# A change to a kernel

A Trainium2 kernel in raw Bass. Each change is traced through the code before it is run; then its result is given, and at the end why.

## The inputs

From the reference program:

~~~python
D_MODEL = 1024
BATCH = 1
SEQ = 512
DEPTH = 2
CHUNK = 64
N_MIXERS = 2
N_A = (DEPTH + 1) // 2
N_B = DEPTH // 2
D_RNN = D_MODEL
RG_BLOCKS = 4
RG_BW = D_RNN // RG_BLOCKS
CONV_W = 4
RG_C = 8.0
SB_HEADS = 16
SB_HEAD_DIM = D_MODEL // SB_HEADS
Q_BLOCK = 128
D_FF = int(math.ceil(8 * D_MODEL / 3 / 256) * 256)
RMS_EPS = 1e-6
GRID_W = 64
HEAD_DIM = 64
BLOCK = 128
A_HEADS = 8
A_KV = 2
B_HEADS = 8
B_KV = 2
WINDOW = 128
C_HEADS = 16
NA_ROWS = 8
NA_COLS = 16
MEM_LEN = 256
M_HEADS = 4
M_HEAD_DIM = 128
MEM_W = M_HEADS * M_HEAD_DIM
REL_BUCKETS = 32
REL_MAX_DIST = 128
ROPE_THETA = 10000.0
EPS = 1e-6
MIX_EVEN = A_HEADS * HEAD_DIM + B_HEADS * HEAD_DIM + MEM_W
MIX_ODD = C_HEADS * HEAD_DIM + MEM_W
SPLIT_EVEN = [A_HEADS * HEAD_DIM, A_KV * HEAD_DIM, A_KV * HEAD_DIM,
              B_HEADS * HEAD_DIM, B_KV * HEAD_DIM, B_KV * HEAD_DIM,
              MEM_W, MIX_EVEN]
IN_EVEN = sum(SPLIT_EVEN)
IN_ODD = sum(SPLIT_ODD)
N_EVEN = (DEPTH + 1) // 2
def setup_inputs(seed=0):
    out = dict(first_inputs(seed))
    for name, value in second_inputs(seed + 1).items():
        if name != "x":
            out[name + "_2"] = value
    return out
def setup_inputs(seed=0):
    import zlib
    import numpy as np
    out = dict(_drawn_inputs(seed))
    spreads = {}
    factors = {'norm_mix_g': 3.058,
     'norm_ffn_g': 2.798,
     'a_b_r': 8.0,
     'a_b_i': 8.0,
     'final_g': 2.829,
     'norm_gain_2': 5.211,
     'mem_norm_gain_2': 8.0,
     'q_norm_a_2': 8.0,
     'k_norm_a_2': 8.0,
     'sink_b_2': 8.0,
     'rel_bias_2': 3.503}
    for name, (base, spread) in spreads.items():
        noise = np.random.default_rng([zlib.crc32(name.encode()), seed]).standard_normal(out[name].shape)
        drawn = base * np.exp(spread * noise) if base else spread * noise
        out[name] = __import__('jax').numpy.asarray(drawn.astype(out[name].dtype))
    for name, factor in factors.items():
        out[name] = (out[name] * factor).astype(out[name].dtype)
    return out
~~~

## The kernel

This version passes the check below. Parts that the changes do not touch are left out, as marked.

~~~python
import math
from contextlib import ExitStack
import numpy as np
import concourse.bass as bass
from concourse import mybir
ACT = mybir.ActivationFunctionType
ALU = mybir.AluOpType
AX = mybir.AxisListType
F32 = mybir.dt.float32
F32R = mybir.dt.float32r
P = 128
S = 512
D = 1024
KD = D // P
# ... lines 15 to 18 left out
MEM = 256
RB = 4
# ... lines 21 to 25 left out
BW = 384
VEC = {}
_at = 0
for _name, _n in (("mix0", 8), ("mix1", 8), ("ffn0", 8), ("ffn1", 8), ("final", 8), ("even", 8), ("odd", 8),
                  ("memg", 8), ("final2", 8), ("conv_w", 32), ("conv_b", 8), ("b_r", 8), ("b_i", 8),
                  ("lam", 8), ("qn", 1), ("kn", 1), ("sink", 8), ("eps", 1)):
    VEC[_name] = _at
    _at += _n
NVEC = _at
STREAM = [("mem", 8, 16), ("rg_in", 8, 16), ("rg_out", 8, 8),
          ("gu0a", 8, 2 * FFA), ("down0a", FFA, 8), ("gu0b", 8, 2 * FFB), ("down0b", FFB, 8),
          ("sb_qkv", 8, 24), ("sb_out", 8, 8),
          ("gu1a", 8, 2 * FFA), ("down1a", FFA, 8), ("gu1b", 8, 2 * FFB), ("down1b", FFB, 8),
          ("even_in", 8, 28), ("even_out", MIXC, 8), ("odd_in", 8, 40), ("odd_out", MIXC, 8)]
UNIT0, KC = {}, []
for _name, _k, _n in STREAM:
# ... lines 42 to 47 stand in the diff
def wait(eng, sem, value):
    if not isinstance(value, int) or value > 0:
        eng.wait_ge(sem, value)
STICK, GQA, WIN, MEMA, NBR = "stick", "gqa", "win", "mem", "nbr"
# ... lines 52 to 64 left out
NORMS = {n: i for i, n in enumerate(("mem", "mix0", "ffn0", "mix1", "ffn1", "final", "even", "odd", "final2"))}
SQUARES = {n: 8 * (i if i < NORMS["even"] else i - 1) for n, i in NORMS.items()}
ROOTS = {n: max(0, MEM // P + (S // P) * (i - 1)) for n, i in NORMS.items()}
SPLITS = {n: 8 * i for i, n in enumerate(("mem", "mix0", "ffn0", "mix1", "ffn1", "even", "odd"))}
SCALES = {n: i + 1 for i, n in enumerate(SPLITS)}
OUT_BANK = {n: 4 if n.startswith("down") else 0 for n in X0}
# ... lines 71 to 92 left out
def program(nc, a):
    with ExitStack() as ctx:
        def sb(name, shape, dt=F32):
            return ctx.enter_context(nc.sbuf_tensor(name, shape, dt))
        def sem(name):
            return ctx.enter_context(nc.semaphore(name))
        def dram(name, shape):
            return nc.dram_tensor(name, shape, F32, kind="Internal").ap()
        X = sb("X", [P, KD, S])
        Hh = sb("Hh", [P, KD, S], F32R)
        Hl = sb("Hl", [P, KD, S], F32R)
# ... lines 104 to 108 left out
        vec = sb("vec", [P, NVEC])
        ident = sb("ident", [P, P])
        ones = sb("ones", [P, P])
        sq = sb("sq", [P, 2, S])
        acc = sb("acc", [P, S])
        rstd = sb("rstd", [P, S])
        warm = sb("warm", [P, 1])
        root_col = sb("root_col", [P, 2, 8])
        gs = sb("gs", [P, 2 * S + 4])
        rt = sb("rt", [P, S])
        rm = sb("rm", [P, S])
# ... lines 120 to 124 left out
        stat = sb("stat", [P, 5, 8])
        nsink = stat[:, 0, :]
        scr = sb("scr", [P, 12800])
        gx, sg = gs[:, 0:S], gs[:, S:2 * S]
# ... lines 129 to 135 stand in the diff
        ga, gt, ge, hs, yr = part(4104, 2, S), part(5128, 2, S), part(6152, 2, S), part(7176, 2, S), part(8200, 2, S)
        wri = scr[:, 9224:10248].rearrange("p (g k n) -> p g k n", g=2, k=2)
        a2, lt = part(10248, 2, S), part(11272, 8, 8)
        QT, KT, VT, Vn = part(0, 2, S), part(1024, 2, S), part(2048, 2, S), part(3072, 2, S)
        Pb = part(4096, 4, S)
        PT = part(6144, 2, 4 * S)
        KT2 = part(10240, 2, S)
        ropes = part(11264, 2, S)
        rope_c, rope_s = ropes[:, 0, :], ropes[:, 1, :]
        beta = [scr[:, 10240:11264], sq.rearrange("p a b -> p (a b)")]
        keep = [scr[:, 11264:12288], ht.rearrange("p a b -> p (a b)")]
# ... lines 147 to 154 left out
        yt, xr, rf = acc, gx, rm
        ps = [ctx.enter_context(nc.psum_tensor(f"ps{i}", [P, S], F32)) for i in range(2)]
        sc, tr = (ctx.enter_context(nc.psum_tensor(n, [P, 2, S], F32)) for n in ("sc", "tr"))
        ps += [sc[:, 0, :], sc[:, 1, :], tr[:, 0, :], tr[:, 1, :]]
        ps += [ctx.enter_context(nc.psum_tensor(f"ps{i}", [P, S], F32)) for i in range(6, 8)]
        d_memk, d_memv = dram("d_memk", (2, P, 4, MEM)), dram("d_memv", (2, P, 2, S))
        d_rel = dram("d_rel", (8, S))
        w_in = [sem("w_in0"), sem("w_in1")]
# ... lines 163 to 169 stand in the diff
        sg_ok, sg2_ok, acc2_ok = sem("sg_ok"), sem("sg2_ok"), sem("acc2_ok")
        prod_ok = sem("prod_ok")
        hh_ok, h_ok, r_ok = sem("hh_ok"), sem("h_ok"), sem("r_ok")
        xr_ok, gfe_ok, th_ok = sem("xr_ok"), sem("gfe_ok"), sem("th_ok")
        s_gate, gs_ok, qs_ok = sem("s_gate"), sem("gs_ok"), sem("qs_ok")
        x_ok, xf_ok = sem("x_ok"), sem("xf_ok")
        s_silu, s_prod = sem("s_silu"), sem("s_prod")
        yh_ok, y_ok = sem("yh_ok"), sem("y_ok")
        lam_e, lam_ok, dv = sem("lam_e"), sem("lam_ok"), sem("dv")
        xe_ok, ge_ok, xc_ok, ri_mm = sem("xe_ok"), sem("ge_ok"), sem("xc_ok"), sem("ri_mm")
        ri_ok, at_ok, m2_ok, mult_ok = sem("ri_ok"), sem("at_ok"), sem("m2_ok"), sem("mult_ok")
        yr_ok, wri_in, a_ok, pad_ok = sem("yr_ok"), sem("wri_in"), sem("a_ok"), sem("pad_ok")
        t_s, t_nm, t_e, t_p, t_t, t_pt = (sem(n) for n in ("t_s", "t_nm", "t_e", "t_p", "t_t", "t_pt"))
        t_in, t_nr = sem("t_in"), sem("t_nr")
        t_av = sem("t_av")
        v_tp, v_ok = sem("v_tp"), sem("v_ok")
        sb_ok, yt_ok = sem("sb_ok"), sem("yt_ok")
        one_ok = sem("one_ok")
        qa_ms, qa_std, qa_rc, qa_rs, qa_bc, qa_qn, qa_sw, qa_t, q_ok = (
            sem(n) for n in ("qa_ms", "qa_std", "qa_rc", "qa_rs", "qa_bc", "qa_qn", "qa_sw", "qa_t", "q_ok"))
        ka_own, kb_ok, rf_ok, ns_ok = sem("ka_own"), sem("kb_ok"), sem("rf_ok"), sem("ns_ok")
        rel_mm, rel_ok, rel_st = sem("rel_mm"), sem("rel_ok"), sem("rel_st")
        ew_in, en_in = [sem("ew_in0"), sem("ew_in1")], [sem("en_in0"), sem("en_in1")]
        em_ok = sem("em_ok")
        m_st = [sem(f"m_st{i}") for i in range(4)]
        m_in, fin = sem("m_in"), sem("fin")
        block = ctx.enter_context(nc.Block())
        def v_col(name, i=0):
            return vec[:, VEC[name] + i:VEC[name] + i + 1]
        @block.sync
        def _(sp):
# ... lines 201 to 234 stand in the diff
                else:
                    pool.wait_ge(taken, i + 1)
                if is_v:
                    dst, src = d_memv[layer, :, :, m * P:(m + 1) * P], memO[:, i % 4, :].rearrange("p (c d) -> p c d", c=2)
# ... lines 239 to 247 stand in the diff
            for dst, src in ((onehot, "onehot"), (rel, "rel"), (band, "band")):
                pool.dma_start(dst, a[src]).then_inc(rel_in, 16)
            pool.wait_ge(rel_ok, 1)
            pool.dma_start(d_rel, relv).then_inc(rel_st, 16)
            pool.wait_ge(rel_st, 16)
            pool.wait_ge(q_ok, 5)
            for i in range(4):
                if i >= 2:
                    pool.wait_ge(sb_ok, 8 * (i - 1))
                for h in range(2):
                    row = bass.AP(d_rel.tensor, (2 * i + h) * S, [[1, P], [1, BW]])
                    pool.dma_start(Ew[:, 2 * (i % 2) + h, :], row).then_inc(ew_in[i % 2], 16)
            def load_mem(layer, seg, n_v):
                pool.wait_ge(t_s, STEP0[seg])
                pool.wait_ge(v_ok, n_v)
# ... lines 263 to 272 left out
            def mask_bias(i, hp, par):
# ... lines 274 to 276 left out
                for lo, hi, off in ((16, 48, 0), (0, 48, 32), (0, 32, 80)):
                    w = hi - lo
                    n = w // 16
                    pool.tensor_tensor(Em[par][hp][:, 8 * off:8 * (off + w)].rearrange("p (n k c) -> p n k c", n=n, k=8),
                                       e3[:, :, lo:hi].rearrange("p k (n c) -> p n k c", n=n),
                                       nmask[:, off:off + w].rearrange("p (n c) -> p n c", n=n).unsqueeze(2)
                                       .to_broadcast([P, n, 8, 16]), ALU.add).then_inc(em_ok, 1)
# ... lines 284 to 294 left out
            pool.wait_ge(acc_ok, SQUARES["odd"] + KD)
# ... lines 296 to 301 left out
        def _(pe):
# ... lines 303 to 307 left out
            def unit(u, slot, bank, kc=KD, rh=Hh, rl=Hl, n=S, ready=None, after=None):
                pe.wait_ge(w_lo, u + 1)
                for k in range(kc):
                    if ready:
                        pe.wait_ge(ready[0], ready[1] + k + 1)
                    mm = products(slot, bank, k, kc, rh, rl, n)
                    if k == kc - 1:
                        mm.then_inc(w_used, 1)
                    if after and k in after:
                        after[k]()
            def first_units(u, banks, norm):
                if norm in AFTER:
                    pe.wait_ge(x_ok, X0[AFTER[norm]] + 7)
                unit(u, 0, banks[0], ready=(h_ok, SPLITS[norm]), after={6: lambda: mean_square(norm, later=True)})
                if norm in AFTER:
                    pe.wait_ge(x_ok, X0[AFTER[norm]] + 8)
                unit(u + 1, 1, banks[1], after={3: lambda: spread(norm)})
# ... lines 325 to 331 stand in the diff
                if not later:
                    spread(name, n)
            def spread(name, n=S, diag=rstd, bank=ps[6]):
                for c in range(n // P):
                    pe.wait_ge(rs_ok, ROOTS[name] + c + 1)
                    mm = pe.matmul(bank[:, c * P:(c + 1) * P], ones[:, :], diag[:, c * P:(c + 1) * P],
                                   start=True, stop=True)
                mm.then_inc(bc_ok, 1)
            def out_proj(name, kc, ybase):
                u0, x0, b0 = UNIT0[name], X0[name], OUT_BANK[name]
# ... lines 342 to 345 left out
                with pe.Fori(1, 4) as it:
                    for m in range(2):
                        pe.wait_ge(x_ok, 2 * it + (x0 + m - 1))
                        unit(2 * it + (u0 + m), m, ps[b0 + m], kc, Yh, Yl)
            def begin(name, m, k0, k1):
                u, kc = UNIT0[name] + m, OUT_KC[name]
                if k0 == 0:
                    pe.wait_ge(w_lo, u + 1)
                for k in range(k0, k1):
                    pe.wait_ge(y_ok, OUT_Y[name] + k + 1)
                    mm = products(m, ps[m], k, kc, Yh, Yl, S)
                    if k == kc - 1:
                        mm.then_inc(w_used, 1)
            def ffn_in(name, chunks, p0, ready):
                u0 = UNIT0[name]
# ... lines 361 to 373 left out
            def transpose_v(vt, n, bank=ps[7]):
                for c in range(n):
                    mm = pe.transpose(bank[:, c * P:(c + 1) * P], vt[:, c * P:(c + 1) * P], ident[:, :])
                mm.then_inc(v_tp, 1)
# ... lines 378 to 419 left out
            def values_pair(kind, g, par, o, grp, v_need):
                pe.wait_ge(t_pt, g + 1)
                pe.wait_ge(v_ok, v_need)
# ... lines 423 to 432 left out
            def pump(j, nu, u0, t0, slot0):
                for x in range(j * nu, (j + 1) * nu):
                    q, k = x // 8, x % 8
                    if k == 0:
                        pe.wait_ge(w_lo, u0 + (q + 1))
                        pe.wait_ge(taken, t0 + (q - 1))
                    mm = products((slot0 + q) % 2, ps[(slot0 + q) % 2], k, KD, Hh, Hl, S)
                    if k == 7:
                        mm.then_inc(w_used, 1)
            def plain_units(name, first, n):
# ... lines 443 to 474 stand in the diff
                                       start=(k == 0), stop=(k == 1))
                    mm.then_inc(ri_mm, 1)
            for n in range(RB):
                for q in range(4):
                    if q < 2:
                        wait(pe, xe_ok, 2 * n + q - 1)
# ... lines 481 to 493 stand in the diff
            def ffn(layer):
                p0 = 22 * layer
                ffn_in(f"gu{layer}a", FFA, p0, f"ffn{layer}")
                out_proj(f"down{layer}a", FFA, Y0[f"ffn{layer}"])
# ... lines 498 to 500 left out
            def pairs8(seg, kind, name, nu, nv0):
                g0, o0, ub, tb = STEP0[seg], OUT0[seg], UNIT0[name], TAKEN0[name]
                pe.wait_ge(taken, tb)
                first_units(ub, ps, "mix1" if kind == STICK else "odd")
                plain_units(name, 2, 1)
                def pair(i, par, first, last):
# ... lines 507 to 510 left out
                    for t in range(4):
                        g = 8 * i + (g0 + 2 * t)
                        if t == 0:
                            pe.wait_ge(taken, nu * i + (tb + 2))
                        scores(kind, g, par, t, first=first and t == 0)
                        pumped(2 * t)
                        if t == 0:
                            pe.wait_ge(taken, nu * i + (tb + 3))
                            wait(pe, v_ok, i + nv0)
# ... lines 520 to 543 left out
            def end_pair(kind, g, o, grp, v_need, name, first_q):
                pe.wait_ge(taken, TAKEN0[name] + first_q - 1)
# ... lines 546 to 667 left out
        def _(act):
            def split(u, slot, kc):
                if kc == 0:
                    return
                act.wait_ge(w_in[slot], 8 * (u - slot) + 16)
                wait(act, w_used, u - 1)
                act.activation(Wh[:, slot, 0:kc * P], Wr[:, slot, 0:kc * P], ACT.Copy).then_inc(w_hi, 1)
            def square(norm, m, src, n=S):
                wait(act, acc_ok, SQUARES[norm] + m - 1)
                act.activation(sq[:, m % 2, 0:n], src, ACT.Square).then_inc(sq_ok, 1)
            def root(norm, n=S):
                act.wait_ge(ms_ok, NORMS[norm] + 1)
                act.activation(root_col[:, 0, 0:n // P], ps[6][:, 0:n // P], ACT.Sqrt, bias=v_col("eps"),
                               scale=1.0 / D).then_inc(std_ok, 1)
            def row_scale(norm, dst=rt, bank=ps[6], n=S):
                act.wait_ge(bc_ok, NORMS[norm] + 1)
                act.activation(dst[:, 0:n], bank[:, 0:n], ACT.Copy).then_inc(r_ok, 1)
            def chunk_hi(dst, src, gain):
                act.activation(dst, src, ACT.Copy, scale=gain).then_inc(hh_ok, 1)
            def out_proj(name, norm):
                u0, x0 = UNIT0[name], X0[name]
# ... lines 689 to 703 left out
            def ffn_in(name, chunks, p0, ybase, begun=False):
                u0 = UNIT0[name]
# ... lines 706 to 756 left out
            def mem_exps(seg, g, j):
                act.wait_ge(t_nm, NM0[seg] + (g - STEP0[seg]) + 1)
                wait(act, t_t, g - 3)
                act.activation(Pb[:, j % 4, 0:MEM], sc[:, j % 2, 0:MEM], ACT.Exp, bias=stat[:, 1, j:j + 1],
                               scale=P ** -0.5, accum_out=stat[:, 2, j:j + 1]).then_inc(t_e, 1)
            def mem_copy_t(g, j):
                b = j % 4
                act.wait_ge(t_t, g + 1)
                act.activation(PT[:, j // 4, :].rearrange("p (c q) -> p c q", c=4)[:, 0:2, b * P:(b + 1) * P],
                               tr[:, j % 2, 0:MEM].rearrange("p (c q) -> p c q", c=2), ACT.Copy).then_inc(t_pt, 1)
            def y_hi(o, chunk):
                act.wait_ge(yt_ok, o + 1)
                act.activation(Yh[:, chunk, :], yt[:, :], ACT.Copy).then_inc(yh_ok, 1)
            def copy_v(nv, par, bank=ps[7]):
                act.wait_ge(v_tp, nv)
# ... lines 772 to 818 stand in the diff
                act.activation(a2, ga, ACT.Square).then_inc(at_ok, 1)
            def rg_root(n):
                act.wait_ge(m2_ok, n + 1)
                act.activation(gt, gt, ACT.Sqrt).then_inc(mult_ok, 1)
            for n in range(RB):
                for q in range(2):
                    split(u0 + 4 * n + q + 2, q, KD)
                if n:
                    rg_decay(n - 1)
                    rg_root(n - 1)
                split(u0 + 4 * n + 4, 0, kc_of(u0 + 4 * n + 4))
                if n:
                    rg_hi(n - 1)
                for t in range(4):
# ... lines 833 to 846 stand in the diff
            def take(tag, t, o=0):
                if tag == "gate":
                    act.wait_ge(taken, t)
                    wait(act, yt_ok, o)
                    act.activation(sg[:, :], gx[:, :], ACT.Tanh).then_inc(th_ok, 1)
                elif tag in ("ka", "qa"):
                    act.wait_ge(taken, t)
                    act.activation(sq[:, 0, :], sq[:, 1, :], ACT.Square).then_inc(qs_ok, 1)
            def pairs8(seg, kind, name, nu, nv0, tags, y0):
                g0, o0, ub, tb = STEP0[seg], OUT0[seg], UNIT0[name], TAKEN0[name]
# ... lines 857 to 860 left out
                if kind == NBR:
                    act.activation(rf[:, :], ps[6][:, :], ACT.Copy, scale=DH ** -0.5).then_inc(rf_ok, 1)
                split(ub + 3, 1, KD)
                def pair(i, par, first, last):
                    n_pump = (0 if kind == STICK else 1) if last else nu
                    def pumped(j):
                        if last and kind == STICK and j == 0:
                            split(ub + 25, 1, KD)
                        for q in range(n_pump):
                            slot = (nu * par + 3 + q) % 2
# ... lines 871 to 893 left out
            def mem_heads(seg, name, first_q, y0):
# ... lines 895 to 900 left out
                for i in range(2):
                    for j in range(8):
# ... lines 903 to 912 left out
                        for q in range(2):
                            u = ub + first_q + 4 + 2 * i + q
                            if 4 * q == j:
                                split(u + 1, (u + 1) % 2, kc_of(u + 1))
                            if 4 * q + 3 == j:
                                take("gate", TAKEN0[name] + first_q + 4 + 2 * i + q + 1, o0 + 2 * i + q)
                split(u + 2, u % 2, kc_of(u + 2))
# ... lines 920 to 925 stand in the diff
            ffn(1, "final")
            root("final")
            act.wait_ge(prod_ok, 2)
            act.activation(root_col[:, 0, 4:8], root_col[:, 0, 4:8], ACT.Sqrt, bias=v_col("eps"), scale=1.0 / D)\
                .then_inc(std_ok, 1)
            def head_root(r):
                act.wait_ge(qa_ms, r + 1)
                act.activation(root_col[:, 0, :], ps[7][:, 0:8], ACT.Sqrt, bias=v_col("eps")).then_inc(qa_std, 1)
            ub, tb = UNIT0["even_in"], TAKEN0["even_in"]
# ... lines 935 to 952 left out
            for i in range(8):
# ... lines 954 to 963 left out
                for t in range(4):
# ... lines 965 to 979 left out
                    if i == 0 and t == 1:
                        act.wait_ge(taken, tb + 4)
# ... lines 982 to 996 left out
        def _(dve):
            def split(u, slot, kc):
                if kc == 0:
                    return
                dve.wait_ge(w_hi, u + 1)
                w = slice(0, kc * P)
                dve.tensor_tensor(Wl[:, slot, w], Wr[:, slot, w], Wh[:, slot, w].bitcast(F32), ALU.subtract).then_inc(w_lo, 1)
            def add_square(norm, m, n=S):
                base = SQUARES[norm] + m
                dve.wait_ge(sq_ok, base + 1)
                if m == 0:
                    dve.tensor_copy(acc[:, 0:n], sq[:, 0, 0:n]).then_inc(acc_ok, 1)
                else:
                    dve.wait_ge(acc_ok, base)
                    dve.tensor_tensor(acc[:, 0:n], acc[:, 0:n], sq[:, m % 2, 0:n], ALU.add).then_inc(acc_ok, 1)
# ... lines 1012 to 1018 left out
            def inverse_root(norm, n=S):
                dve.wait_ge(std_ok, NORMS[norm] + 1)
                dve.reciprocal(root_col[:, 1, 0:n // P], root_col[:, 0, 0:n // P]).then_inc(rc_ok, 1)
                dve.wait_ge(rc_ok, NORMS[norm] + 1)
                for c in range(n // P):
                    dve.tensor_scalar(rstd[:, c * P:(c + 1) * P], ident[:, :], root_col[:, 1, c:c + 1], None, ALU.mult)\
                        .then_inc(rs_ok, 1)
            def chunk_lo(dst, src, gain, hi, count):
                dve.wait_ge(hh_ok, count)
                dve.scalar_tensor_tensor(dst, src, gain, hi.bitcast(F32), ALU.mult, ALU.subtract).then_inc(h_ok, 1)
# ... lines 1029 to 1042 left out
            def out_proj(name, nrm):
                u0, x0, b0 = UNIT0[name], X0[name], OUT_BANK[name]
# ... lines 1045 to 1062 left out
            def ffn_in(name, chunks, p0, y0, begun=False):
                u0 = UNIT0[name]
# ... lines 1065 to 1129 left out
            def after_exp(kind, g, t):
# ... lines 1131 to 1137 left out
                if kind == WIN:
                    dve.tensor_tensor(stat[:, 2, two], stat[:, 2, two], stat[:, 4, two], ALU.add).then_inc(t_nr, 2)
                    dve.wait_ge(t_nr, inner + 2)
                dve.reciprocal(stat[:, 3, two], stat[:, 2, two]).then_inc(t_nr, 2)
# ... lines 1142 to 1145 left out
            def mem_before_exp(seg, g, j):
                inner = IN0[seg] + (g - STEP0[seg])
                dve.wait_ge(t_s, g + 1)
                dve.tensor_reduce(stat[:, 0, j:j + 1], sc[:, j % 2, 0:MEM], AX.X, ALU.max).then_inc(t_in, 1)
                dve.wait_ge(t_in, inner + 1)
                dve.tensor_scalar(stat[:, 1, j:j + 1], stat[:, 0, j:j + 1], -P ** -0.5, None, ALU.mult).then_inc(t_nm, 1)
            def mem_after_exp(seg, g, j):
                inner = NRM0[seg] + (g - STEP0[seg])
                dve.wait_ge(t_e, g + 1)
                dve.reciprocal(stat[:, 3, j:j + 1], stat[:, 2, j:j + 1]).then_inc(t_nr, 1)
# ... lines 1156 to 1158 left out
            def mixed(kind, heads_done, gate_t, y_done):
                dve.wait_ge(t_av, heads_done)
                wait(dve, y_ok, y_done)
                if gate_t is not None:
                    dve.wait_ge(th_ok, y_done + (1 - Y0["even"]))
                    dve.scalar_tensor_tensor(sg[:, :], sg[:, :], 1.0, gx[:, :], ALU.add, ALU.mult).then_inc(sg_ok, 1)
# ... lines 1165 to 1175 left out
                else:
                    dve.tensor_tensor(yt[:, :], ps[6][:, :], sg[:, :], ALU.mult).then_inc(yt_ok, 1)
            def y_lo(chunk, count):
                dve.wait_ge(yh_ok, count)
# ... lines 1180 to 1210 stand in the diff
                ins.then_inc(dv, 1)
# ... lines 1212 to 1230 stand in the diff
            u0 = UNIT0["rg_in"]
            dve.wait_ge(r_ok, SCALES["mix0"])
            def conv(n, q):
                dve.wait_ge(w_used, u0 + 4 * n + q + 1)
                dve.tensor_tensor(xp[:, q, 3:3 + S], ps[q][:, :], rt[:, :], ALU.mult).then_inc(xe_ok, 1)
# ... lines 1236 to 1238 left out
                link(dve.tensor_scalar(xc[:, q, :], xp[:, q, 3:3 + S], v_col("conv_w", 24 + c), v_col("conv_b", c),
                                       ALU.mult, ALU.add))
                for tap in (2, 1, 0):
                    ins = dve.scalar_tensor_tensor(xc[:, q, :], xp[:, q, tap:tap + S], v_col("conv_w", 8 * tap + c),
                                                   xc[:, q, :], ALU.mult, ALU.add)
                    if tap:
                        link(ins)
                ins.then_inc(xc_ok, 1)
            def rg_lo(n):
                for q in range(2):
                    c = 2 * n + q
                    dve.wait_ge(yh_ok, c + 1)
                    dve.tensor_tensor(Yl[:, c, :], yr[:, q, :], Yh[:, c, :].bitcast(F32), ALU.subtract).then_inc(y_ok, 1)
# ... lines 1252 to 1260 stand in the diff
                    link(dve.tensor_tensor_scan(hs[:, q, :], ga[:, q, :], gt[:, q, :], 0.0, ALU.mult, ALU.add))
# ... lines 1262 to 1267 stand in the diff
                    conv(n, q)
# ... lines 1269 to 1288 stand in the diff
            def take(tag, u, slot, par=0, prior=0):
                dve.wait_ge(w_used, u + 1)
                bank = ps[slot][:, :]
                if tag == "gate":
                    wait(dve, sg_ok, prior)
                    dve.scalar_tensor_tensor(gx[:, :], bank, 0.5, rt[:, :], ALU.mult, ALU.mult).then_inc(taken, 1)
                elif tag in ("q", "k", "v"):
                    dst = {"q": QT, "k": KT, "v": VT}[tag][:, par, :]
                    dve.tensor_tensor(dst, bank, rt[:, :], ALU.mult).then_inc(taken, 1)
                elif tag == "qw":
                    dve.scalar_tensor_tensor(QT[:, par, :].rearrange("p (b q) -> p b q", b=4),
                                             bank.rearrange("p (b q) -> p b q", b=4)[:, :, ::-1], DH ** -0.5,
                                             rt[:, :].rearrange("p (b q) -> p b q", b=4)[:, :, ::-1],
                                             ALU.mult, ALU.mult).then_inc(taken, 1)
                elif tag in ("kn", "vn"):
                    dve.tensor_tensor((KT if tag == "kn" else VT)[:, par, :].rearrange("p (g r c) -> p g r c", g=4, r=GR),
                                      bank.rearrange("p (r g c) -> p g r c", g=4, r=GR),
                                      rt[:, :].rearrange("p (r g c) -> p g r c", g=4, r=GR), ALU.mult).then_inc(taken, 1)
                elif tag == "qn":
                    dve.tensor_tensor(QT[:, par, :].rearrange("p (g r c) -> p g r c", g=4, r=GR),
                                      bank.rearrange("p (r g c) -> p g r c", g=4, r=GR)[:, :, ::-1, ::-1],
                                      rf[:, :].rearrange("p (r g c) -> p g r c", g=4, r=GR)[:, :, ::-1, ::-1],
                                      ALU.mult).then_inc(taken, 1)
                elif tag == "kb":
# ... lines 1313 to 1315 left out
                    ins.then_inc(taken, 1)
                elif tag in ("ka", "qa"):
                    wait(dve, qa_qn, prior)
                    dve.tensor_tensor(sq[:, 1, :], bank, rt[:, :], ALU.mult).then_inc(taken, 1)
            def pairs8(seg, kind, name, nu, y0, tags):
# ... lines 1321 to 1324 left out
                dve.wait_ge(r_ok, SCALES[norm])
# ... lines 1326 to 1331 left out
                def pair(i, par, first, last):
                    n_pump = (0 if kind == STICK else 1) if last else nu
                    def pumped(j):
                        if last and kind == STICK and j == 0:
                            split(ub + 25, 1, KD)
                        for q in range(n_pump):
                            slot = (nu * par + 3 + q) % 2
# ... lines 1339 to 1513 left out
def tables():
# ... lines 1515 to 1523 left out
    pos = np.arange(S)
# ... lines 1525 to 1545 left out
def kernel(**inputs):
# ... lines 1547 to 1557 left out
    mem = [units(x["w_mem_kv_2"][layer]) for layer in range(2)]
# ... lines 1559 to 1585 left out
    vec = {"mix0": cols(x["norm_mix_g"][0]), "mix1": cols(x["norm_mix_g"][1]), "ffn0": cols(x["norm_ffn_g"][0]),
# ... lines 1587 to 1606 left out
~~~

## The check

Each version is built for the chip and then run in the instruction-level simulator with its race detector on. The run must end, and the outputs must be finite and agree with the reference within bounds. A version can fail by a data race, a semaphore race, a deadlock, NaN or inf, wrong values, a read of memory that it has not written, or a refusal by the build. The simulator fills memory that was never written with NaN and refuses most reads of bytes that still belong to an earlier tile.

## Change 1, to the kernel above

~~~diff
--- before.py
+++ after.py
@@ -42,6 +42,8 @@
     UNIT0[_name] = len(KC)
     KC += [_k] * _n
 NUNITS = len(KC)
+HEAD = list(range(12)) + list(range(16, 32)) + list(range(12, 16))
+UNIT0["rg_in"], MEM_LAST = 12, 28
 assert all(n % 2 == 0 for _, _, n in STREAM)
 def kc_of(u):
     return KC[u] if u < NUNITS else 0
@@ -129,7 +131,8 @@
         blk_mean, swap, below = consts[:, 0, :], consts[:, 1, :], consts[:, 2, :]
         def part(off, n, w):
             return scr[:, off:off + n * w].rearrange("p (n w) -> p n w", n=n)
-        memX, memV, memO = part(0, KD, MEM), part(2048, 2, MEM), part(2560, 4, MEM)
+        memX, memO = part(0, KD, MEM), part(11336, 4, MEM)
+        memV = [scr[:, 12360:12360 + MEM], rm[:, MEM:2 * MEM]]
         memHh = Yh[:, 8:12, :].rearrange("p a b -> p (a b)").rearrange("p (m s) -> p m s", s=MEM)
         memHl = Yl[:, 8:12, :].rearrange("p a b -> p (a b)").rearrange("p (m s) -> p m s", s=MEM)
         xp, xc, gr, gi = part(0, 2, 516), part(1032, 2, S), part(2056, 2, S), part(3080, 2, S)
@@ -163,7 +166,7 @@
         w_hi, w_lo = sem("w_hi"), sem("w_lo")
         w_used = sem("w_used")
         taken = sem("taken")
-        mem_in = sem("mem_in")
+        mem_in, v_in = [sem("mem_in0"), sem("mem_in1")], sem("v_in")
         c_in, x_in, rope_in, rel_in = sem("c_in"), sem("x_in"), sem("rope_in"), sem("rel_in")
         sq_ok, acc_ok = sem("sq_ok"), sem("acc_ok")
         ms_ok, std_ok, rc_ok, rs_ok, bc_ok = (sem(n) for n in ("ms_ok", "std_ok", "rc_ok", "rs_ok", "bc_ok"))
@@ -201,34 +204,38 @@
             def load(u, slot, src):
                 wait(sp, w_lo, u - 1)
                 sp.dma_start(Wr[:, slot, 0:src.shape[1]], src).then_inc(w_in[slot], 16)
-            sp.dma_start(memX, a["mem"]).then_inc(mem_in, 16)
+            sp.dma_start(vec[:, :], a["vec"]).then_inc(v_in, 16)
+            for pos, row in enumerate(HEAD):
+                load(pos, pos % 2, a["w8"][row])
+                if pos == 1:
+                    for half in range(2):
+                        ms = slice(4 * half, 4 * half + 4)
+                        sp.dma_start(memX[:, ms, :], a["mem"][:, ms, :]).then_inc(mem_in[half], 16)
+                    sp.dma_start(X[:, :, :], a["x"]).then_inc(x_in, 16)
             row0 = {}
             for name, kc, n in STREAM:
                 u0, w, row = UNIT0[name], a[f"w{kc}"], row0.get(kc, 0)
                 row0[kc] = row + n
+                if name in ("mem", "rg_in"):
+                    continue
                 if name == "even_in":
                     for j in range(n):
                         load(u0 + j, j % 2, w[row + EVEN_ROWS[j]])
                     continue
-                peel = 2 if u0 == 0 else 0
-                for j in range(peel):
-                    load(j, j, w[j])
-                if u0 == 0:
-                    sp.dma_start(X[:, :, :], a["x"]).then_inc(x_in, 16)
-                with sp.Fori(0, (n - peel) // 2) as it:
+                with sp.Fori(0, n // 2) as it:
                     for slot in range(2):
-                        load(2 * it + (u0 + peel + slot), slot, w[2 * it + (row + peel + slot)])
+                        load(2 * it + (u0 + slot), slot, w[2 * it + (row + slot)])
             for m in range(KD):
                 sp.wait_ge(xf_ok, 8 + m + 1)
                 sp.dma_start(a["out"][m], X[:, m, :]).then_inc(fin, 16)
             sp.wait_ge(fin, 16 * KD)
         @block.gpsimd
         def _(pool):
-            for dst, src in ((vec[:, :], "vec"), (ident[:, :], "ident"), (ones[:, :], "ones"),
+            for dst, src in ((ident[:, :], "ident"), (ones[:, :], "ones"),
                              (consts[:, :, :], "consts"), (tri_free[:, :], "tri_free"), (nmask[:, :], "nmask")):
                 pool.dma_start(dst, a[src]).then_inc(c_in, 16)
             pool.dma_start(scr[:, 9224:10248], a["wri"][0]).then_inc(wri_in, 16)
-            for i in range(16):
+            def store_mem(i):
                 layer, is_v, m = i // 8, (i // 4) % 2, i % 4
                 if is_v:
                     pool.wait_ge(v_ok, i - 3 if i < 8 else i - 7)
@@ -239,9 +246,18 @@
                 else:
                     dst, src = d_memk[layer, :, m, :], memO[:, i % 4, :]
                 pool.dma_start(dst, src).then_inc(m_st[i % 4], 16)
+            for i in range(12):
+                m = i - 3
+                if 1 <= m < KD:
+                    pool.wait_ge(sq_ok, SQUARES["mix0"] + m + 1)
+                    pool.wait_ge(acc_ok, SQUARES["mix0"] + m)
+                    pool.tensor_tensor(acc[:, :], acc[:, :], sq[:, m % 2, :], ALU.add).then_inc(acc_ok, 1)
+                store_mem(i)
             for n in range(1, RB):
                 pool.wait_ge(ri_mm, 4 * n)
                 pool.dma_start(scr[:, 9224:10248], a["wri"][n]).then_inc(wri_in, 16)
+            for i in range(12, 16):
+                store_mem(i)
             pool.wait_ge(t_p, STEP0["gqa"])
             pool.wait_ge(t_av, STEP0["gqa"] // 4)
             pool.dma_start(ropes, a["rope"]).then_inc(rope_in, 16)
@@ -325,7 +341,7 @@
             def mean_square(name, n=S, later=False):
                 pe.wait_ge(acc_ok, SQUARES[name] + 8)
                 if NORMS[name] == 0:
-                    pe.wait_ge(c_in, 6 * 16)
+                    pe.wait_ge(c_in, 5 * 16)
                 for c in range(n // P):
                     mm = pe.matmul(ps[6][:, c:c + 1], acc[:, c * P:(c + 1) * P], ones[:, 0:1], start=True, stop=True)
                 mm.then_inc(ms_ok, 1)
@@ -443,32 +459,26 @@
                 for q in range(first, first + n):
                     pe.wait_ge(taken, TAKEN0[name] + q - 1)
                     unit(UNIT0[name] + q, q % 2, ps[q % 2])
-            unit(0, 0, ps[0], KD, memHh, memHl, MEM, ready=(h_ok, 0))
-            mean_square("mem", MEM, later=True)
-            unit(1, 1, ps[1], KD, memHh, memHl, MEM)
-            spread("mem", MEM)
-            for i in range(2, 16):
-                wait(pe, taken, i - 3)
-                unit(i, i % 2, ps[i % 4], KD, memHh, memHl, MEM)
-                if i % 8 > 4 or i == 8:
-                    nv = i - 5 if i <= 8 else i - 9
+            def mem_unit(u, bank, **kw):
+                unit(u, u % 2, ps[bank], KD, memHh, memHl, MEM, **kw)
+            mem_unit(0, 0, ready=(h_ok, 0))
+            mem_unit(1, 1)
+            mem_unit(2, 2, after={5: lambda: mean_square("mem", MEM, later=True)})
+            mem_unit(3, 3, after={3: lambda: spread("mem", MEM)})
+            for i in range(4, 12):
+                pe.wait_ge(taken, i - 3)
+                mem_unit(i, i % 4)
+                if 5 <= i <= 8:
                     pe.wait_ge(taken, i)
-                    wait(pe, v_ok, nv)
-                    transpose_v(memV[:, (i - 1) % 2, :], 2)
-                if i == 7:
-                    mean_square("mix0", later=True)
-                if i == 8:
-                    spread("mix0")
-            pe.wait_ge(taken, 16)
-            pe.wait_ge(v_ok, 7)
-            transpose_v(memV[:, 1, :], 2)
+                    wait(pe, v_ok, i - 5)
+                    transpose_v(memV[(i - 1) % 2], 2)
             u0 = UNIT0["rg_in"]
             def gates(n):
                 pe.wait_ge(wri_in, 16 * (n + 1))
                 pe.wait_ge(xc_ok, 2 * n + 2)
                 wait(pe, ri_ok, 4 * n)
                 if n == 0:
-                    pe.wait_ge(v_ok, 8)
+                    pe.wait_ge(v_ok, 4)
                 for t in range(4):
                     for k in range(2):
                         mm = pe.matmul(ps[4 + t][:, :], wri[:, t // 2, k, (t % 2) * P:(t % 2 + 1) * P], xc[:, k, :],
@@ -481,13 +491,31 @@
                     else:
                         wait(pe, gs_ok, 2 * n + q - 3)
                     if n == 0:
-                        pe.wait_ge(taken, 13 + q)
-                    unit(u0 + 4 * n + q, q % 2, ps[q], ready=(h_ok, SPLITS["mix0"]) if n == 0 and q == 0 else None)
+                        pe.wait_ge(taken, 9 + q)
+                    if n == 0 and q == 0:
+                        unit(u0, 0, ps[0], ready=(h_ok, SPLITS["mix0"]),
+                             after={1: lambda: mean_square("mix0", later=True), 6: lambda: spread("mix0")})
+                    else:
+                        unit(u0 + 4 * n + q, q % 2, ps[q])
                     if q == 2:
                         gates(n)
+            def turn_mem(i):
+                pe.wait_ge(taken, i + 1)
+                pe.wait_ge(v_ok, i - 8)
+                transpose_v(memV[i % 2], 2)
+            pe.wait_ge(ri_ok, 4 * RB)
+            for i in range(12, 16):
+                if i < 14:
+                    pe.wait_ge(gs_ok, i - 5)
+                else:
+                    pe.wait_ge(taken, i - 1)
+                mem_unit(MEM_LAST + i - 12, 2 + i % 2)
+                if i > 12:
+                    turn_mem(i - 1)
             pe.wait_ge(xe_ok, 2 * RB)
-            for m in range(2):
-                begin("rg_out", m, 0, 6)
+            begin("rg_out", 0, 0, 6)
+            turn_mem(15)
+            begin("rg_out", 1, 0, 6)
             for m in range(2):
                 begin("rg_out", m, 6, 8)
             out_proj("rg_out", KD, Y0["rg"])
@@ -772,47 +800,44 @@
                 act.activation(Vn[:, par, :], bank[:, :], ACT.Copy).then_inc(v_ok, 1)
             split(0, 0, KD)
             split(1, 1, KD)
-            act.wait_ge(mem_in, 16)
-            act.wait_ge(c_in, 6 * 16)
+            act.wait_ge(v_in, 16)
+            act.activation(warm[:, :], v_col("eps"), ACT.Sqrt)
             for m in range(KD):
+                act.wait_ge(mem_in[m // 4], 16)
                 chunk_hi(memHh[:, m, :], memX[:, m, :], v_col("memg", m))
+            for m in range(KD):
+                if m == 4:
+                    split(2, 0, KD)
                 square("mem", m, memX[:, m, :], MEM)
+            split(3, 1, KD)
             root("mem", MEM)
-            split(2, 0, KD)
+            split(4, 0, KD)
             row_scale("mem", rm, n=MEM)
             def store_v(i):
                 act.wait_ge(v_tp, (i - 3) if i < 8 else (i - 7))
                 wait(act, m_st[i % 4], 16 * (i // 4))
                 act.activation(memO[:, i % 4, :], ps[7][:, 0:MEM], ACT.Copy).then_inc(v_ok, 1)
-            for i in range(16):
-                if i % 8 > 4 or i == 8:
+            act.wait_ge(x_in, 16)
+            for i in range(3, 12):
+                split(i + 2, i % 2, KD)
+                if i < 11:
+                    chunk_hi(Hh[:, i - 3, :], X[:, i - 3, :], v_col("mix0", i - 3))
+                    square("mix0", i - 3, X[:, i - 3, :])
+                if 5 <= i <= 8:
                     store_v(i - 1)
-                if i:
-                    split(i + 2, i % 2, KD)
-                if i == 1:
-                    act.wait_ge(x_in, 16)
-                if 1 <= i < 5:
-                    for m in (2 * i - 2, 2 * i - 1):
-                        chunk_hi(Hh[:, m, :], X[:, m, :], v_col("mix0", m))
-                        square("mix0", m, X[:, m, :])
-                if i == 7:
-                    root("mix0")
-                if i == 9:
-                    row_scale("mix0")
-            store_v(15)
-            act.wait_ge(lam_ok, 1)
-            act.activation(lt[:, 1, :], lt[:, 0, :], ACT.Exp, scale=-1.0).then_inc(lam_e, 1)
-            for s in m_st:
-                act.wait_ge(s, 64)
+            root("mix0")
+            row_scale("mix0")
             u0 = UNIT0["rg_in"]
             def rg_hi(n):
                 for q in range(2):
                     act.wait_ge(yr_ok, 2 * n + q + 1)
                     act.activation(Yh[:, 2 * n + q, :], yr[:, q, :], ACT.Copy).then_inc(yh_ok, 1)
-            def rg_decay(n):
+            def rg_decay(n, between=None):
                 act.wait_ge(ri_ok, 4 * n + 4)
                 act.wait_ge(lam_ok, 2)
                 for q in range(2):
+                    if q and between:
+                        between()
                     act.activation(ga[:, q, :], gr[:, q, :], ACT.Exp, scale=lt[:, 6, 2 * n + q:2 * n + q + 1]).then_inc(a_ok, 1)
                     act.activation(gt[:, q, :], gr[:, q, :], ACT.Tanh, scale=lt[:, 7, 2 * n + q:2 * n + q + 1]).then_inc(a_ok, 1)
                 act.wait_ge(a_ok, 4 * n + 4)
@@ -833,14 +858,23 @@
                     act.wait_ge(ri_mm, 4 * n + t + 1)
                     act.activation((gr, gi)[t // 2][:, t % 2, :], ps[4 + t][:, :], ACT.Sigmoid,
                                    bias=v_col(("b_r", "b_i")[t // 2], 2 * n + t % 2)).then_inc(ri_ok, 1)
+                split(u0 + 4 * n + 5, 1, KD)
                 if n == RB - 1:
-                    rg_decay(n)
-                split(u0 + 4 * n + 5, 1, kc_of(u0 + 4 * n + 5))
-                if n == RB - 1:
+                    split(MEM_LAST + 2, 0, KD)
+                    rg_decay(n, lambda: split(MEM_LAST + 3, 1, KD))
+                    split(MEM_LAST + 4, 0, KD)
+                    store_v(12)
                     rg_root(n)
+                    store_v(13)
+                    split(MEM_LAST + 5, 1, KD)
                 for q in range(2):
                     act.wait_ge(gs_ok, 2 * n + q + 1)
                     act.activation(ge[:, q, :], ge[:, q, :], ACT.Gelu_apprx_tanh).then_inc(ge_ok, 1)
+                if n == 0:
+                    act.wait_ge(lam_ok, 1)
+                    act.activation(lt[:, 1, :], lt[:, 0, :], ACT.Exp, scale=-1.0).then_inc(lam_e, 1)
+            store_v(14)
+            store_v(15)
             rg_hi(RB - 1)
             out_proj("rg_out", "ffn0")
             ffn(0, "mix1")
@@ -920,6 +954,8 @@
                 mem_copy_t(g0 + 14, 6)
                 mem_copy_t(g0 + 15, 7)
                 y_hi(o0 + 3, 11)
+            for s in m_st:
+                act.wait_ge(s, 64)
             pairs8("stick", STICK, "sb_qkv", 3, 8, ("q", "k", "v"), Y0["sb"])
             y_hi(7, 7)
             out_proj("sb_out", "ffn1")
@@ -1180,31 +1216,40 @@
                 dve.tensor_tensor(Yl[:, chunk, :], yt[:, :], Yh[:, chunk, :].bitcast(F32), ALU.subtract).then_inc(y_ok, 1)
             split(0, 0, KD)
             split(1, 1, KD)
-            dve.wait_ge(c_in, 6 * 16)
+            dve.wait_ge(v_in, 16)
+            for m in range(KD):
+                chunk_lo(memHl[:, m, :], memX[:, m, :], v_col("memg", m), memHh[:, m, :], m + 1)
+            for m in range(KD):
+                if m == 4:
+                    split(2, 0, KD)
+                add_square("mem", m, MEM)
+            split(3, 1, KD)
+            dve.wait_ge(c_in, 5 * 16)
+            inverse_root("mem", MEM)
+            split(4, 0, KD)
+            dve.wait_ge(r_ok, SCALES["mem"])
+            def take_mem(i, bank):
+                dve.wait_ge(w_used, (i if i < 12 else MEM_LAST + i - 12) + 1)
+                if i % 8 < 4:
+                    wait(dve, m_st[i % 4], 16 * (i // 4))
+                    dst = memO[:, i % 4, :]
+                else:
+                    wait(dve, v_tp, i - 5 if i < 8 else i - 9)
+                    dst = memV[i % 2]
+                dve.tensor_tensor(dst, ps[bank][:, 0:MEM], rm[:, 0:MEM], ALU.mult).then_inc(taken, 1)
+            for i in range(3):
+                take_mem(i, i)
+            for i in range(3, 12):
+                split(i + 2, i % 2, KD)
+                take_mem(i, i % 4)
+                if i < 11:
+                    m = i - 3
+                    chunk_lo(Hl[:, m, :], X[:, m, :], v_col("mix0", m), Hh[:, m, :], SPLITS["mix0"] + m + 1)
+                if i == 3:
+                    add_square("mix0", 0)
+            inverse_root("mix0")
             dve.tensor_tensor(gfe[:, :], vec[:, VEC["final"]:VEC["final"] + 8], vec[:, VEC["even"]:VEC["even"] + 8],
                               ALU.mult).then_inc(gfe_ok, 1)
-            for m in range(KD):
-                chunk_lo(memHl[:, m, :], memX[:, m, :], v_col("memg", m), memHh[:, m, :], m + 1)
-                add_square("mem", m, MEM)
-            inverse_root("mem", MEM)
-            split(2, 0, KD)
-            dve.wait_ge(r_ok, SCALES["mem"])
-            for i in range(16):
-                dve.wait_ge(w_used, i + 1)
-                if i % 8 < 4:
-                    wait(dve, m_st[i % 4], 16 * (i // 4))
-                    dve.tensor_tensor(memO[:, i % 4, :], ps[i % 4][:, 0:MEM], rm[:, 0:MEM], ALU.mult).then_inc(taken, 1)
-                else:
-                    wait(dve, v_tp, i - 5 if i < 8 else i - 9)
-                    dve.tensor_tensor(memV[:, i % 2, :], ps[i % 4][:, 0:MEM], rm[:, 0:MEM], ALU.mult).then_inc(taken, 1)
-                if i:
-                    split(i + 2, i % 2, KD)
-                if 1 <= i < 5:
-                    for m in (2 * i - 2, 2 * i - 1):
-                        chunk_lo(Hl[:, m, :], X[:, m, :], v_col("mix0", m), Hh[:, m, :], SPLITS["mix0"] + m + 1)
-                        add_square("mix0", m)
-                if i == 7:
-                    inverse_root("mix0")
             steps = [0]
             def link(ins):
                 steps[0] += 1
@@ -1212,19 +1257,19 @@
                 dve.wait_ge(dv, steps[0])
             lam = vec[:, VEC["lam"]:VEC["lam"] + 8]
             dve.scalar_tensor_tensor(lt[:, 0, :], lam, -1.0, lam, ALU.mult, ALU.max).then_inc(lam_ok, 1)
-            dve.wait_ge(lam_e, 1)
-            link(dve.tensor_scalar(lt[:, 2, :], lt[:, 1, :], 2.0, None, ALU.add))
-            link(dve.reciprocal(lt[:, 3, :], lt[:, 2, :]))
-            link(dve.tensor_tensor(lt[:, 1, :], lt[:, 1, :], lt[:, 3, :], ALU.mult))
-            link(dve.tensor_tensor(lt[:, 2, :], lt[:, 1, :], lt[:, 1, :], ALU.mult))
-            link(dve.tensor_scalar(lt[:, 3, :], lt[:, 2, :], 1.0 / 15, None, ALU.mult))
-            for d in (13, 11, 9, 7, 5, 3):
-                link(dve.scalar_tensor_tensor(lt[:, 3, :], lt[:, 3, :], 1.0 / d, lt[:, 2, :], ALU.add, ALU.mult))
-            link(dve.scalar_tensor_tensor(lt[:, 3, :], lt[:, 3, :], 1.0, lt[:, 1, :], ALU.add, ALU.mult))
-            link(dve.tensor_scalar(lt[:, 4, :], lam, 0.0, 8.0, ALU.min, ALU.mult))
-            link(dve.scalar_tensor_tensor(lt[:, 6, :], lt[:, 3, :], -16.0, lt[:, 4, :], ALU.mult, ALU.add))
-            dve.tensor_scalar(lt[:, 7, :], lt[:, 6, :], -1.0, None, ALU.mult).then_inc(lam_ok, 1)
-            dve.wait_ge(v_tp, 8)
+            def decay_rates():
+                dve.wait_ge(lam_e, 1)
+                link(dve.tensor_scalar(lt[:, 2, :], lt[:, 1, :], 2.0, None, ALU.add))
+                link(dve.reciprocal(lt[:, 3, :], lt[:, 2, :]))
+                link(dve.tensor_tensor(lt[:, 1, :], lt[:, 1, :], lt[:, 3, :], ALU.mult))
+                link(dve.tensor_tensor(lt[:, 2, :], lt[:, 1, :], lt[:, 1, :], ALU.mult))
+                link(dve.tensor_scalar(lt[:, 3, :], lt[:, 2, :], 1.0 / 15, None, ALU.mult))
+                for d in (13, 11, 9, 7, 5, 3):
+                    link(dve.scalar_tensor_tensor(lt[:, 3, :], lt[:, 3, :], 1.0 / d, lt[:, 2, :], ALU.add, ALU.mult))
+                link(dve.scalar_tensor_tensor(lt[:, 3, :], lt[:, 3, :], 1.0, lt[:, 1, :], ALU.add, ALU.mult))
+                link(dve.tensor_scalar(lt[:, 4, :], lam, 0.0, 8.0, ALU.min, ALU.mult))
+                link(dve.scalar_tensor_tensor(lt[:, 6, :], lt[:, 3, :], -16.0, lt[:, 4, :], ALU.mult, ALU.add))
+                dve.tensor_scalar(lt[:, 7, :], lt[:, 6, :], -1.0, None, ALU.mult).then_inc(lam_ok, 1)
             for q in range(2):
                 dve.memset(xp[:, q, 0:3], 0.0).then_inc(pad_ok, 1)
             dve.wait_ge(pad_ok, 2)
@@ -1252,9 +1297,11 @@
             def rg_square(n):
                 dve.wait_ge(at_ok, n + 1)
                 dve.scalar_tensor_tensor(gt, a2, 1.0, gt, ALU.add, ALU.mult).then_inc(m2_ok, 1)
-            def rg_scan(n):
+            def rg_scan(n, between=None):
                 dve.wait_ge(mult_ok, n + 1)
                 link(dve.tensor_tensor(gt, gt, gi, ALU.mult))
+                if between:
+                    between()
                 wait(dve, yr_ok, 2 * n)
                 wait(dve, y_ok, 2 * n)
                 for q in range(2):
@@ -1262,6 +1309,11 @@
                 for q in range(2):
                     dve.wait_ge(ge_ok, 2 * n + q + 1)
                     dve.tensor_tensor(yr[:, q, :], hs[:, q, :], ge[:, q, :], ALU.mult).then_inc(yr_ok, 1)
+            def rg_gate(n, q):
+                dve.wait_ge(w_used, u0 + 4 * n + q + 3)
+                wait(dve, yr_ok, 2 * n)
+                dve.tensor_tensor(ge[:, q, :], ps[2 + q][:, :], rt[:, :], ALU.mult).then_inc(gs_ok, 1)
+                split(u0 + 4 * n + q + 4, q, KD)
             for n in range(RB):
                 for q in range(2):
                     split(u0 + 4 * n + q + 2, q, KD)
@@ -1269,20 +1321,23 @@
                 if n:
                     rg_square(n - 1)
                     rg_scan(n - 1)
-                for q in range(2):
-                    dve.wait_ge(w_used, u0 + 4 * n + q + 3)
-                    wait(dve, yr_ok, 2 * n)
-                    dve.tensor_tensor(ge[:, q, :], ps[2 + q][:, :], rt[:, :], ALU.mult).then_inc(gs_ok, 1)
-                    split(u0 + 4 * n + q + 4, q, kc_of(u0 + 4 * n + q + 4))
-                    if q == 0:
-                        if n:
-                            rg_lo(n - 1)
-                        dve.wait_ge(ri_ok, 4 * n + 4)
-                        dve.wait_ge(xc_ok, 2 * n + 2)
-                        link(dve.tensor_tensor(gi, gi, xc, ALU.mult))
-                        if n == RB - 1:
-                            rg_square(n)
-            rg_scan(RB - 1)
+                rg_gate(n, 0)
+                if n:
+                    rg_lo(n - 1)
+                dve.wait_ge(ri_ok, 4 * n + 4)
+                dve.wait_ge(xc_ok, 2 * n + 2)
+                link(dve.tensor_tensor(gi, gi, xc, ALU.mult))
+                rg_gate(n, 1)
+                if n == 0:
+                    decay_rates()
+            split(MEM_LAST + 2, 0, KD)
+            take_mem(12, 2)
+            split(MEM_LAST + 3, 1, KD)
+            take_mem(13, 3)
+            rg_square(RB - 1)
+            split(MEM_LAST + 4, 0, KD)
+            take_mem(14, 2)
+            rg_scan(RB - 1, lambda: (split(MEM_LAST + 5, 1, KD), take_mem(15, 3)))
             rg_lo(RB - 1)
             out_proj("rg_out", "ffn0")
             ffn(0, "mix1")
~~~

### Trace

1. Hunks in order.
 - `HEAD`, `UNIT0["rg_in"]=12`, `MEM_LAST=28`: weight units renumbered.
 - `memO` at scr 11336..12360. `memV` becomes scr 12360..12616 and `rm[:,256:512]`.
 - Semaphores `mem_in[0..1]` and `v_in`.
 - sync: `vec` load, HEAD loop, two mem halves, X.
 - gpsimd: five `c_in` DMAs, adds into `acc`, `store_mem` split 12 + 4.
 - PE: `c_in` 80, mem units 0..11, rg units 12..27, mem units 28..31, `turn_mem`.
 - ACT and DVE: reordered splits, `store_v`, `take_mem`, and lambda work. The `m_st` 64 wait moves to before stick.

2. Weight numbering. HEAD gives positions 0..11 rows 0..11, positions 12..27 rows 16..31, positions 28..31 rows 12..15. That is 32 entries, so rg_out stays at unit 32. `row0` advances before `continue`, so later rows hold. `load` waits w_lo >= pos-1, which means split pos-2 has read that Wr slot. ACT waits w_in at `8*(u-slot)+16`, for example 32 at u=2, the slot's second load.

3. Do the split sequences agree? ACT: 0,1,2,3,4, then i=3..11 gives 5..13. Each rg n gives 12+4n+2..+5, so 14..17, 18..21, 22..25, 26..29. Then come 30,31,32,33. DVE: 0..4, 5..13, per n two splits plus two inside `rg_gate` (14..17 up to 26..29), then 30,31,32,33. Both are complete and in order, with slot = u%2.

4. Start-up. ACT reads vec after `v_in` 16 and memX chunk m after `mem_in[m//4]`. DVE reads memX after `hh_ok`. At m=4, `split(2)` needs w_used 1; PE unit 0 needs w_lo 1 and h_ok 8, all issued before the squares. Unit 2 calls mean_square after k=5: acc_ok 8 comes from DVE m=4..7, after DVE split 2, with no cycle. ACT root follows split 3 (w_used 2). Unit 3 needs w_lo 4, then spread needs rs_ok. DVE `inverse_root` reads ident after c_in 80. Five DMAs give exactly 80, and `vec` has left that group. Whether an omitted line waits for 96 is not visible.

5. Pool and acc. SQUARES["mix0"]=8. DVE m=0 copies to acc, making acc_ok 9. The PE read of the old acc precedes it through ms_ok, std_ok. Pool i=4 (m=1) waits sq_ok 10 and acc_ok 9, and leaves 10. m=7 at i=10 leaves 16. Each add waits on the previous completion. All operands are SBUF fp32. ACT square m waits acc_ok 8+m-1, so sq[m%2] has been consumed.

6. Can Pool stall ACT in a ring? Pool i=4 adds before `store_mem(4)`, which waits v_ok 1. ACT reaches `store_v(4)` at i=5 after square 2, which needs only acc_ok 9. ACT i=8 square 5 needs acc_ok 12, from Pool i=6, behind store_mem(5) with v_ok 2 (ACT i=6). ACT i=10 needs 14, from Pool i=8, behind store_mem(7) with v_ok 4 (ACT i=8). Each step looks back, so no ring.

7. Mem banks. Unit i uses ps[i%4] after taken i-3, the take of unit i-4. Unit 11 waits 8. For rg n=0, unit q waits taken 9+q, the take of unit 8+q in bank q. memV: take 6 waits v_tp 1 and take 7 waits 2. Transposes at i=5..8 read memV[0],[1],[0],[1], writing ps[7] after v_ok 0,1,2,3. take 8 waits m_st[0] 32, from stores 0 and 4.

8. Does memV[1] in `rm` collide with the scale? `row_scale("mem", rm, n=MEM)` writes columns 0..255; take writes 256..511 and reads 0..255. These are disjoint. `rf` is written only in the even and odd segments.

9. Scratch against the rg buffers. yr ends at 9224, wri at 10248, a2 at 11272, lt at 11336, memO at 12360, memV[0] at 12616, under 12800. There is no overlap, so removing `dve.wait_ge(v_tp, 8)` and the early m_st waits exposes nothing in rg. The xp and xc writes over memX follow sq_ok 8 and DVE's own reads, whose results PE consumed before w_used let DVE proceed.

10. mix0 scale. Rg unit 0 runs mean_square after k=1 (acc_ok 16) and spread after k=6. ACT root follows split(13), which needs w_used 12, unit 11. DVE inverse_root follows take 11. Neither waits for unit 12 to finish. ps[6] was read by row_scale mem before ACT's mix0 squares, so acc_ok 16 orders the new write. gates(0) writes ps[7] after v_ok 4, the fourth copy, and ps[6] after xc_ok, behind DVE's r_ok wait.

11. Lambda. DVE signals lam_ok 1 before rg. ACT raises lam_e at the end of n=0, after gelu on gs_ok 1,2. DVE calls `decay_rates` after `rg_gate(0,1)`, which gives gs_ok 2. `split(17)` inside it waits w_hi 18, issued by ACT before the gelus. ACT first needs lam_ok 2 at n=1. The `link` count is taken at call time, so it keeps DVE order.

12. Tail. PE waits ri_ok 16. Unit 28 into ps[2] waits gs_ok 7 and unit 29 into ps[3] waits gs_ok 8, the last gate reads. ACT split 30 needs w_used 29: unit 28 needs w_lo 29 from rg_gate(3,0). ACT split 31 needs unit 29, w_lo 30 from rg_gate(3,1). DVE take 12 (w_used 29, v_tp 3), split 31, take 13 (v_tp 4). turn_mem(12) has taken 13, v_ok 4, giving v_tp 5. ACT split 32 needs unit 30, which needs taken 13. rg_square needs at_ok 4, raised before ACT's split 32.

13. Further: take 14 needs v_tp 5. ACT `store_v(12)` gives v_ok 5, then root takes m2_ok 4. turn_mem(13) uses v_ok 5, store_v(13) follows, then split 33 needs unit 31 (taken 14, w_lo 32). DVE's `between` runs split 33 and take 15 (w_used 32, v_tp 6). turn_mem(14) waits taken 15, v_ok 6. store_v(15) needs turn_mem(15), which follows begin of chunks 0..5. That needs w_lo 33 and six Y chunks, completed by rg_lo(2). turn_mem(15) needs taken 16 and v_ok 7, both reached. rg_hi(3) comes only afterwards, and begin stops at chunk 6. The loop closes without a cycle.

14. Are memHh and memHl intact for units 28..31? They live in chunks 8..11 of Yh and Yl; rg writes only chunks 0..7. ps[7] was released by ri_ok 16.

15. Stores. Pool issues 12..15 after v_ok 5..8, each memO slot rewritten only after m_st 48. ACT waits for 64 before stick, whose `keep` overlaps memO. Which engine first writes keep, and the ffn scratch, lie in omitted lines; the printed lines show no overlap before that wait.

16. Forecast: nothing printed breaks. The riskiest access is the late `memV[1]`/ps[7] traffic beside rg, closed by `pe.wait_ge(ri_ok, 4 * RB)` with the v_ok and v_tp waits. What remains open is omitted code using the moved memO range or the old c_in count. A pass is expected.

Verdict before the run: it passes the check (chance of passing: 83 in 100).

### Result

The version passed the check. It also gave the right result on a Trainium2 chip.

## Why change 1 passed

A near version failed with a semaphore race:

~~~text
SemaphoreRace: Activation (I-7404) waits for semaphore $106 mem_in >= 16, which can be met by SP (I-55) (incremented it to 16) and also by SP (I-56) (incremented it to 32): on hardware the wait may pass after either.
~~~

From that version to this one:

~~~diff
--- before.py
+++ after.py
@@ -167,5 +167,5 @@
         w_used = sem("w_used")
         taken = sem("taken")
-        mem_in, v_in = sem("mem_in"), sem("v_in")
+        mem_in, v_in = [sem("mem_in0"), sem("mem_in1")], sem("v_in")
         c_in, x_in, rope_in, rel_in = sem("c_in"), sem("x_in"), sem("rope_in"), sem("rel_in")
         sq_ok, acc_ok = sem("sq_ok"), sem("acc_ok")
@@ -209,6 +209,7 @@
                 load(pos, pos % 2, a["w8"][row])
                 if pos == 1:
-                    for m0 in (0, 4):
-                        sp.dma_start(memX[:, m0:m0 + 4, :], a["mem"][:, m0:m0 + 4, :]).then_inc(mem_in, 16)
+                    for half in range(2):
+                        ms = slice(4 * half, 4 * half + 4)
+                        sp.dma_start(memX[:, ms, :], a["mem"][:, ms, :]).then_inc(mem_in[half], 16)
                     sp.dma_start(X[:, :, :], a["x"]).then_inc(x_in, 16)
             row0 = {}
@@ -803,5 +804,5 @@
             act.activation(warm[:, :], v_col("eps"), ACT.Sqrt)
             for m in range(KD):
-                act.wait_ge(mem_in, 16 * (m // 4 + 1))
+                act.wait_ge(mem_in[m // 4], 16)
                 chunk_hi(memHh[:, m, :], memX[:, m, :], v_col("memg", m))
             for m in range(KD):
~~~

The place most easily broken is the load of `memX`, now split into two DMAs that SP issues back to back with no wait between them. ACT starts on chunks 0 to 3 once the first half is in. The near version put both on one `mem_in` and waited `16 * (m // 4 + 1)`. Its message says that `mem_in >= 16` can be met by SP I-55 or by SP I-56, so the wait did not identify the first half.

The DMA page of the Trainium skill gives the rule. Up to 16 engines each post +1, and two DMAs in flight on one semaphore can fill each other's count, so 16 need not mean that the first has landed. Here `.then_inc(mem_in[half], 16)` and `act.wait_ge(mem_in[m // 4], 16)` give each half its own count: 16 can come only from that half. DVE reads a chunk after `hh_ok`, so it inherits the order.

The rest holds by counts. `acc_ok` passes from 9 to 16 through Pool's waited adds. The late memory units wait for `gs_ok` 7 and 8, then `taken` 13 and 14. `memO` and `memV[0]` (11336 to 12616) lie above `lt`, which ends at 11336.

The trace in hindsight. The forecast was right. Steps 5 to 7 and 12 to 13 carry the verdict, with the Pool adds, the bank reuse and the tail cycle; their counts recompute. Step 4 covers the tied risk only in passing: it names `mem_in[m//4]` but never asks whether one semaphore would have sufficed for two DMAs in flight, which is what the near run tests. Steps 4, 8 and 15 rest partly on left-out lines: another wait on the old `c_in` total, other writers of `rm`, and the first writer of `keep`. The simulator pass settles those doubts for the checker; the correct chip result supports the version on hardware, without proving every timing.

To carry over. When a change splits one DMA into several that are in flight together and a consumer waits for a part, check that each part has its own semaphore; a lower threshold on a shared one does not identify which DMA has landed.
